# A change to a kernel

A Trainium2 kernel in raw Bass. Each change is traced through the code before it is run; then its result is given, and at the end why.

## The inputs

From the reference program:

~~~python
D_MODEL = 1024
BATCH = 1
SEQ = 1024
DEPTH = 2
DEC_BATCH = 8
DEC_SEQ = 16
PAST_LEN = 128
CHUNK = 64
Q_BLOCK = 128
N_MIXERS = 2
N_MLA = (DEPTH + 1) // 2
N_SB = DEPTH // 2
MLA_HEADS = 8
MLA_NOPE = 128
MLA_ROPE = 64
MLA_V = 128
MLA_Q_LORA = 512
MLA_KV_LORA = 256
MLA_IN = MLA_Q_LORA + MLA_KV_LORA + MLA_ROPE
ROPE_THETA = 10000.0
SB_HEADS = 16
SB_HEAD_DIM = 64
SB_WIDTH = SB_HEADS * SB_HEAD_DIM
D_FF = 4 * D_MODEL
EPS = 1e-6
kernel_name = 'hybrid_mla_stickbreaking_streaming_step'
_drawn_inputs = setup_inputs
def setup_inputs(seed: int = 0) -> dict:
    key = jax.random.key(seed)
    ks = jax.random.split(key, 24)
    f32 = jnp.float32
    def w(k, shape, fan_in):
        return jax.random.normal(k, shape, f32) * (fan_in ** -0.5)
    def gain(k, shape):
        return 1.0 + 0.1 * jax.random.normal(k, shape, f32)
    return {
        'x_prompt': jax.random.normal(ks[0], (BATCH, SEQ, D_MODEL), f32),
        'x_sample': jax.random.normal(ks[1], (DEC_BATCH, DEC_SEQ, D_MODEL), f32),
        'cache_mla_ckv': jax.random.normal(ks[2], (N_MLA, DEC_BATCH, PAST_LEN, MLA_KV_LORA), f32),
        'cache_mla_krope': jax.random.normal(ks[3], (N_MLA, DEC_BATCH, PAST_LEN, MLA_ROPE), f32),
        'cache_sb_k': jax.random.normal(ks[4], (N_SB, DEC_BATCH, PAST_LEN, SB_HEADS, SB_HEAD_DIM), f32),
        'cache_sb_v': jax.random.normal(ks[5], (N_SB, DEC_BATCH, PAST_LEN, SB_HEADS, SB_HEAD_DIM), f32),
        'norm_mix': gain(ks[6], (DEPTH, D_MODEL)),
        'norm_mlp': gain(ks[7], (DEPTH, D_MODEL)),
        'norm_final': gain(ks[8], (D_MODEL,)),
        'mla_w_in': w(ks[9], (N_MLA, D_MODEL, MLA_IN), D_MODEL),
        'mla_g_q': gain(ks[10], (N_MLA, MLA_Q_LORA)),
        'mla_w_qb': w(ks[11], (N_MLA, MLA_Q_LORA, MLA_HEADS * (MLA_NOPE + MLA_ROPE)), MLA_Q_LORA),
        'mla_g_kv': gain(ks[12], (N_MLA, MLA_KV_LORA)),
        'mla_w_kvb': w(ks[13], (N_MLA, MLA_KV_LORA, MLA_HEADS * (MLA_NOPE + MLA_V)), MLA_KV_LORA),
        'mla_w_o': w(ks[14], (N_MLA, MLA_HEADS * MLA_V, D_MODEL), MLA_HEADS * MLA_V),
        'sb_w_in': w(ks[15], (N_SB, D_MODEL, 3 * SB_WIDTH), D_MODEL),
        'sb_w_o': w(ks[16], (N_SB, SB_WIDTH, D_MODEL), SB_WIDTH),
        'mlp_w_up': w(ks[17], (DEPTH, D_MODEL, D_FF), D_MODEL),
        'mlp_w_down': w(ks[18], (DEPTH, D_FF, D_MODEL), D_FF),
    }
def setup_inputs(seed=0):
    import zlib
    import numpy as np
    out = dict(_drawn_inputs(seed))
    spreads = {}
    factors = {'mla_g_q': 3.319}
    for name, (base, spread) in spreads.items():
        noise = np.random.default_rng([zlib.crc32(name.encode()), seed]).standard_normal(out[name].shape)
        drawn = base * np.exp(spread * noise) if base else spread * noise
        out[name] = __import__('jax').numpy.asarray(drawn.astype(out[name].dtype))
    for name, factor in factors.items():
        out[name] = (out[name] * factor).astype(out[name].dtype)
    return out
~~~

## The kernel

This version passes the check below. Parts that the changes do not touch are left out, as marked.

~~~python
from contextlib import ExitStack
import numpy as np
import concourse.bass as bass
from concourse import mybir
F32 = mybir.dt.float32
F32R = mybir.dt.float32r
BF16 = mybir.dt.bfloat16
ACT = mybir.ActivationFunctionType
ALU = mybir.AluOpType
AX = mybir.AxisListType
P = 128
D_MODEL = 1024
KT = D_MODEL // P
SEQ = 1024
DEC_BATCH, DEC_SEQ, PAST = 8, 16, 128
NPT = SEQ // P
NT = NPT + 1
TOK = NT * P
HEADS, NOPE, ROPE, VDIM = 8, 128, 64, 128
# ... lines 20 to 22 left out
SB_HEADS, SB_DIM = 16, 64
D_FF = 4 * D_MODEL
# ... lines 25 to 31 left out
GQ = 2 * P
# ... lines 33 to 44 left out
        self.sem, self.credit = nc.alloc_semaphore(name), credit
    def start(self, engine):
        engine.sem_inc(self.sem, self.credit)
    def wait(self, engine, count):
        engine.wait_ge(self.sem, count + self.credit)
def mla_input_stage(nc, io, scratch, raw):
    with nc.cleanup_on_exit(), ExitStack() as ctx:
        def sb(name, shape, dt=F32):
            return ctx.enter_context(nc.sbuf_tensor(name, shape, dt))
# ... lines 54 to 81 left out
        half = sb("a_half", [P, 1])
        bank = ctx.enter_context(nc.psum_tensor("a_ps", [P, 8, 512], F32))
# ... lines 84 to 90 left out
        ident = io["ident"]
# ... lines 92 to 101 left out
        def _(sp):
# ... lines 103 to 132 left out
            def store(t):
                sp.wait_ge(s["a_ckv"], t + 1)
                c_out = io["new_p_ckv"][0, 0, t * P:(t + 1) * P, :] if t < NPT else \
                    io["new_s_ckv"][0].rearrange("b s d -> (b s) d")
                sp.dma_start(c_out, ckv[t % 2][:]).then_inc(s[f"a_st{t % 2}"], 16)
                sp.wait_ge(s["a_kr"], t + 1)
                k_out = io["new_p_krope"][0, 0, t * P:(t + 1) * P, :] if t < NPT else \
                    io["new_s_krope"][0].rearrange("b s d -> (b s) d")
                sp.dma_start(k_out, kr[t % 2][:, 0:ROPE]).then_inc(s[f"a_st{t % 2}"], 16)
# ... lines 142 to 251 left out
        def _(dve):
# ... lines 253 to 264 left out
            def latents_lo(t):
                cols = slice(t * P, (t + 1) * P)
# ... lines 267 to 408 left out
def score_columns(q):
    used = (q + 1) * P
    keys = max(used, 2 * P)
# ... lines 412 to 424 left out
STEPS = 2 * NPT
T_TASKS = tasks_before(STEPS)
GROUPS = STEPS // 2
def raw_weights(nc, ctx):
    return [ctx.enter_context(nc.sbuf_tensor(f"raw_{n}", shape, F32)) for n, shape in (
# ... lines 430 to 436 left out
def mla_attention_stage(nc, io, scratch, raw):
    PAIRS = HEADS // 2
# ... lines 439 to 443 left out
    with nc.cleanup_on_exit(), ExitStack() as ctx:
        def sb(name, shape, dt=F32):
            return ctx.enter_context(nc.sbuf_tensor(name, shape, dt))
# ... lines 447 to 457 left out
        bank = ctx.enter_context(nc.psum_tensor("b_ps", [P, 8, 512], F32))
        score = [bank[:, 2 * u:2 * u + 2, :].rearrange("p b c -> p (b c)") for u in range(2)]
        cqT, ckvT, krT, ident = io["cqT"], io["ckvT"], io["krT"], io["ident"]
        def signal(name, credit=0):
            return Signal(nc, name, credit)
# ... lines 463 to 467 left out
        s_done = signal("b_s")
# ... lines 469 to 471 left out
        t_done, t_hi, t_lo = signal("b_t"), signal("b_t_hi"), signal("b_t_lo", 3)
        zero_done = signal("b_zero")
        pv_done, o_done = signal("b_pv", 2), signal("b_o", 1)
        o_out = [signal(f"b_o_out{u}", 16) for u in range(2)]
        def task_bank(m):
            return bank[:, 4 + m % 3, :]
# ... lines 478 to 485 left out
        def _(sp):
# ... lines 487 to 491 left out
            def store(i, g):
                o_done.wait(sp, i * GROUPS + g + 1)
                cols = slice((g % 4) * GQ, (g % 4 + 1) * GQ)
                sp.dma_start(scratch["oT"][2 * i + g // 4, :, cols], o_st[g % 2][:]).then_inc(
                    o_out[g % 2].sem, 16)
# ... lines 497 to 520 left out
        def _(act):
            exp_done.start(act)
            o_done.start(act)
            def project_hi(i, n):
                proj.wait(act, PROJ * i + n + 1)
                ps = project_bank(n)
# ... lines 527 to 589 left out
        def _(dve):
# ... lines 591 to 596 left out
            def project_lo(i, n):
# ... lines 598 to 600 left out
                ps = project_bank(n)
# ... lines 602 to 667 left out
        def _(pe):
            proj.start(pe)
            pv_done.start(pe)
            def project(i, n, first=False):
# ... lines 672 to 675 left out
                ps = project_bank(n)
# ... lines 677 to 694 left out
            def body(i, is_last):
                def scores(n):
# ... lines 697 to 700 left out
                    for at, width, key in chunks:
                        out = score[n % 2][:, at:at + width]
                        keys = slice(key, key + width)
# ... lines 704 to 720 left out
                def values(g):
# ... lines 722 to 757 left out
def mla_sample_stage(nc, io, scratch):
    assert (PAST + DEC_SEQ - 1) // CHUNK <= PAST // CHUNK
    with nc.cleanup_on_exit(), ExitStack() as ctx:
        def sb(name, shape, dt=F32):
            return ctx.enter_context(nc.sbuf_tensor(name, shape, dt))
        def signal(name, credit=0):
            return Signal(nc, name, credit)
# ... lines 765 to 778 left out
        bank = ctx.enter_context(nc.psum_tensor("c_ps", [P, 8, 512], F32))
        q_smp, ckvT, krT, ident = io["q_smp"], io["ckvT"], io["krT"], io["ident"]
# ... lines 781 to 785 left out
        s_done, nmax, nbias, exp_done = (signal(f"c_{n}") for n in ("s", "nm", "nb", "e"))
        recip, normed, t_done, t_out = (signal(f"c_{n}") for n in ("rc", "nd", "t", "to"))
        pv_done, lat_out, o_done, o_out, stored = (signal(f"c_{n}") for n in ("pv", "lo", "o", "oo", "st"))
        block = ctx.enter_context(nc.Block())
        @block.sync
        def _(sp):
            for j in range(4):
                cols = slice(2 * j * (NOPE + VDIM), 2 * (j + 1) * (NOPE + VDIM))
# ... lines 794 to 857 left out
        def _(dve):
# ... lines 859 to 861 left out
            def new_keys(b):
                cols = slice(SEQ + b * DEC_SEQ, SEQ + (b + 1) * DEC_SEQ)
# ... lines 864 to 888 left out
        def _(pe):
# ... lines 890 to 904 left out
            def keys(b):
# ... lines 906 to 928 left out
            def values(b):
# ... lines 930 to 963 left out
class NormToFeatures:
    def __init__(self, nc, ctx, name, x, gain, xn, junk, h_t, bank, ident):
        self.x, self.gain, self.xn, self.junk, self.h_t, self.bank = x, gain, xn, junk, h_t, bank
        self.ident = ident
        self.stat = ctx.enter_context(nc.sbuf_tensor(f"{name}_stat", [P, NT, 3], F32))
        self.half = ctx.enter_context(nc.sbuf_tensor(f"{name}_half", [P, 1], F32))
# ... lines 970 to 1016 left out
def tokens_split(nc, ctx, name):
    hi = ctx.enter_context(nc.sbuf_tensor(f"{name}_h", [P, KT, TOK], F32R))
    with nc.sbuf_tensor(f"{name}_raw", [P, KT, TOK], F32) as raw:
        pass
    return raw, (hi, ctx.enter_context(nc.sbuf_tensor(f"{name}_l", [P, KT, TOK], F32R)))
def output_and_mlp_stage(nc, io, scratch, layer, w_o, load_x, tokens, next_gain):
    final = layer == 1
    CH = 4
    CHUNKS = D_FF // (CH * P)
    GROUP = TOK // 3
# ... lines 1027 to 1031 left out
    with nc.cleanup_on_exit(), ExitStack() as ctx:
        name = f"m{layer}"
        def sb(n, shape, dt=F32, stack=ctx):
            return stack.enter_context(nc.sbuf_tensor(f"{name}_{n}", shape, dt))
        def signal(n, credit=0):
            return Signal(nc, f"{name}_{n}", credit)
# ... lines 1038 to 1061 left out
        bank = ctx.enter_context(nc.psum_tensor(f"{name}_ps", [P, 8, 512], F32))
# ... lines 1063 to 1080 left out
        def _(sp):
# ... lines 1082 to 1092 left out
            if load_x:
                rows = io["x_prompt"][0].rearrange("(t p) d -> p t d", p=P)
# ... lines 1095 to 1105 left out
            def body(c, last):
# ... lines 1107 to 1115 left out
                if final:
                    for t in range(NT):
                        norm_2.normed.wait(sp, t + 1)
                        rows = io["y_prompt"][0, t * P:(t + 1) * P, :] if t < NPT else \
                            io["y_sample"].rearrange("b s d -> (b s) d")
                        sp.dma_start(rows, xn[t % 2][:]).then_inc(y_out[t % 2].sem, 16)
# ... lines 1122 to 1125 left out
        def _(act):
            relu_done.start(act)
            def output_hi(t):
                g = [a <= t < b for a, b in O_PIECES].index(True)
                cols = slice(t * P, (t + 1) * P)
                o_in[g].wait(act, 16)
                act.copy(h_t[0][:, :, cols], o_raw[:, :, cols]).then_inc(o_hi.sem, 1)
            for k in range(KT):
                w_in[k].wait(act, 16)
                act.copy(w_o_t[k][1][0][:], w_o_t[k][0][:]).then_inc(w_hi.sem, 1)
# ... lines 1136 to 1146 left out
            def body(c, last):
                def up_split(j):
                    up_in.wait(act, 16 * (CH * c + j + 1))
                    up_done.wait(act, 3 * (CH * c + j) - 3)
                    act.copy(w_up[j % 2][0][:], up_raw[:]).then_inc(up_hi.sem, 1)
                up_split(0)
                up_split(1)
                for j in range(CH):
                    dn_in.wait(act, 16 * (CH * c + j + 1))
                    dn_done.wait(act, DOWN + DOWN * c)
                    act.copy(w_dn[j][0][:], dn_raw[:]).then_inc(dn_hi.sem, 1)
# ... lines 1158 to 1207 left out
        def _(dve):
# ... lines 1209 to 1211 left out
            def add(t, half, count):
                n = HALVES * t + half
                dn_done.wait(dve, count + n + 1)
                cols = slice(half * 512, (half + 1) * 512)
                dve.tensor_tensor(x[:, t, cols], bank[:, 4 + n % 3, :], x[:, t, cols], ALU.add).then_inc(
# ... lines 1217 to 1241 left out
            def body(c, last):
                for n in range(12):
                    j, g = n // 3, n % 3
                    cols = slice(g * GROUP, (g + 1) * GROUP)
# ... lines 1246 to 1265 left out
        def _(pe):
            up_done.start(pe)
            dn_done.start(pe)
            def down(t, half, w, weights, count, ready=None):
                n = HALVES * t + half
                added.wait(pe, count + n - 2)
# ... lines 1272 to 1278 left out
            for t in range(NT):
                o_lo.wait(pe, t + 1)
                for half in range(HALVES):
                    down(t, half, h_t, [w for _, w in w_o_t], 0,
                         (lambda k: w_lo[k % 2].wait(pe, k // 2 + 1)) if t == half == 0 else None)
# ... lines 1284 to 1311 left out
def sb_operands(nc, ctx, name):
    q = ctx.enter_context(nc.sbuf_tensor(f"{name}_q", [P, 2, SEQ], F32R))
    k = [ctx.enter_context(nc.sbuf_tensor(f"{name}_k{s}", [P, 2, SEQ], F32R)) for s in "hl"]
    return q, k, ctx.enter_context(nc.sbuf_tensor(f"{name}_v", [P, NPT, 2 * SB_DIM], F32))
QK_LOADS = 12
def load_queries_keys(sp, scratch, operands, p, done):
    q, k, _ = operands
    for a in range(2):
        dims = slice(a * SB_DIM, (a + 1) * SB_DIM)
        for s in range(2):
            rows = slice(s * SB_DIM, (s + 1) * SB_DIM)
            sp.dma_start(f32(q[rows, a, :]), scratch["sb_q"][bass.ds(p, 1), s, dims, 0:SEQ].rearrange(
                "o c t -> (o c) t")).then_inc(done, 16)
            for twice in range(2):
                rows = slice(twice * SB_DIM, (twice + 1) * SB_DIM)
                sp.dma_start(f32(k[s][rows, a, :]), scratch["sb_k"][bass.ds(p, 1), s, dims, :].rearrange(
                    "o c t -> (o c) t")).then_inc(done, 16)
def load_values(sp, io, operands, p, done):
    sp.dma_start(operands[2][:], io["new_p_sb_v"][0, 0].rearrange("(t p) h c -> p t (h c)", p=P)[
        :, :, bass.ds(p * 2 * SB_DIM, 2 * SB_DIM)]).then_inc(done, 16)
def sb_input_stage(nc, io, scratch, h_t, sample):
    WIDTH = 512
# ... lines 1334 to 1336 left out
    COLS = TOK // 3
    TASKS = []
# ... lines 1339 to 1356 left out
    def count(test, n, slot=None):
        return sum(test(m) for m in range(max(n, 0)) if slot is None or m % 3 == slot)
    def halves_stored(m):
        return to_halves(m) or turned(m)
    with nc.cleanup_on_exit(), ExitStack() as ctx:
        def sb(name, shape, dt=F32, stack=ctx):
            return stack.enter_context(nc.sbuf_tensor(name, shape, dt))
        def signal(name, credit=0):
            return Signal(nc, name, credit)
# ... lines 1366 to 1369 left out
        for u in range(2 * PIECES):
# ... lines 1371 to 1373 left out
            with nc.sbuf_tensor(f"d_w{u}raw", [P, 2, WIDTH], F32) as raw:
# ... lines 1375 to 1378 left out
        bank = ctx.enter_context(nc.psum_tensor("d_ps", [P, 8, 512], F32))
        w_in = [signal(f"d_w_in{u}") for u in range(2 * PIECES)]
        w_hi, w_lo = signal("d_w_hi"), [signal("d_wlo_dve"), signal("d_wlo_pool")]
        done, rows_out, smp_out = signal("d_done"), signal("d_rows_out"), signal("d_smp_out")
# ... lines 1383 to 1387 left out
        def task_bank(n):
            return bank[:, 4 + n % 4, :]
# ... lines 1390 to 1397 left out
        def _(sp):
# ... lines 1399 to 1404 left out
            def store_rows(n):
                kind, g, t = TASKS[n]
                cols = slice((g % 2) * WIDTH, (g % 2 + 1) * WIDTH)
                rows = io[f"new_{'s' if t == NPT else 'p'}_sb_{kind}"][0].rearrange("b s h c -> (b s) (h c)")
                at = 0 if t == NPT else t * P
                rows_out.wait(sp, count(to_rows, n + 1))
                sp.dma_start(rows[at:at + P, cols], rows_st[n % 3][:]).then_inc(rows_stored[n % 3].sem, 16)
# ... lines 1412 to 1425 left out
            for n in range(N):
# ... lines 1427 to 1429 left out
                if to_halves(n):
                    lo_out.wait(sp, count(to_halves, n + 1))
                    store_halves(n)
                if n >= 1 and turned(n - 1):
                    kt_lo.wait(sp, count(turned, n))
# ... lines 1435 to 1438 left out
                if n == PRELOAD_AT:
                    for u in range(3):
                        half_stored[u].wait(sp, 32 * count(halves_stored, LAST, u))
                        rows_stored[u].wait(sp, 16 * count(to_rows, LAST, u))
                    done.wait(sp, LAST)
                    load_queries_keys(sp, scratch, first_pair, 0, first_in.sem)
                    load_values(sp, io, first_pair, 0, first_in.sem)
            for u in range(3):
                rows_stored[u].wait(sp, 16 * count(to_rows, N, u))
                half_stored[u].wait(sp, 32 * count(halves_stored, N, u))
            first_in.wait(sp, 16 * (QK_LOADS + 1))
        @block.scalar
        def _(act):
            def weights_hi(piece):
                w_in[piece % (2 * PIECES)].wait(act, 16 * (piece // (2 * PIECES) + 1))
                raw, hi, _ = w[piece % (2 * PIECES)]
                act.copy(hi[:], raw[:]).then_inc(w_hi.sem, 1)
            def turned_hi(n):
# ... lines 1457 to 1464 left out
                half_stored[n % 3].wait(act, 32 * count(halves_stored, n, n % 3))
                act.copy(half_st[n % 3][0][:], turn_bank(m)).then_inc(kt_hi.sem, 1)
            for piece in range(PIECES):
                weights_hi(piece)
            for n in range(N):
# ... lines 1470 to 1474 left out
                if to_halves(n):
                    half_stored[n % 3].wait(act, 32 * count(halves_stored, n, n % 3))
                    act.copy(half_st[n % 3][0][:, 0:COLS], task_bank(n)[:, 0:COLS]).then_inc(hi_out.sem, 1)
                if to_sample(n):
                    act.copy(q_smp[:, PAIRS_W * g + t // 3, :], task_bank(n)[:, COLS - P:COLS]).then_inc(
                        smp_out.sem, 1)
                if to_rows(n):
                    rows_stored[n % 3].wait(act, 16 * count(to_rows, n, n % 3))
                    act.copy(rows_st[n % 3][:], task_bank(n)).then_inc(rows_out.sem, 1)
# ... lines 1484 to 1496 left out
        def _(dve):
            for piece in range(0, PIECES, 2):
                weights_rest(dve, piece)
            for n in range(N):
                kind, g, t = TASKS[n]
                hi, lo = (x[:, 0:COLS] for x in half_st[n % 3])
                if to_halves(n):
                    hi_out.wait(dve, count(to_halves, n + 1))
                    if to_sample(n):
                        smp_out.wait(dve, count(to_sample, n + 1))
                    dve.tensor_tensor(lo, task_bank(n)[:, 0:lo.shape[1]], f32(hi), ALU.subtract).then_inc(
                        lo_out.sem, 1)
                if n >= 1 and turned(n - 1):
                    hi, lo = half_st[(n - 1) % 3]
                    kt_hi.wait(dve, count(turned, n))
# ... lines 1512 to 1514 left out
        def _(pe):
            def turn(n):
                m = n - K_FIRST
                rows_out.wait(pe, count(to_rows, n + 1))
                if m >= 2:
                    if turned(n - 2):
                        kt_lo.wait(pe, count(turned, n - 1))
                    else:
                        kt_smp.wait(pe, TASKS[n - 2][1] - 1)
# ... lines 1524 to 1527 left out
            for n in range(N):
                kind, g, t = TASKS[n]
                if n >= 4:
                    if to_halves(n - 4):
                        lo_out.wait(pe, count(to_halves, n - 3))
                    else:
                        rows_out.wait(pe, count(to_rows, n - 3))
                for k in range(KT):
# ... lines 1536 to 1539 left out
                    if kind == "q":
                        at, cols = (t // 3) * P, slice((t % 3) * COLS, (t % 3 + 1) * COLS)
# ... lines 1542 to 1550 left out
class SbSchedule:
    PAIRS = SB_HEADS // 2
    PAIR_STEPS = 2 * NPT
    STEPS = 2 * PAIR_STEPS
    UNITS, GROUPS = STEPS // 2, STEPS // 4
# ... lines 1556 to 1559 left out
    SAMPLE_STEPS = 4
# ... lines 1561 to 1568 left out
    def chunks(cls, n):
        keys = max((cls.where(n)[2] + 1) * P, 2 * P)
# ... lines 1571 to 1586 left out
    def sample_task(cls, n):
# ... lines 1588 to 1590 left out
        return kind, f + cls.SAMPLE_STEPS * (n // cls.STEPS)
# ... lines 1592 to 1596 left out
    def before(cls, n):
# ... lines 1598 to 1602 left out
    def count(cls, m, *wanted):
        kinds = cls.kinds()
        bodies, rest = divmod(m, len(kinds))
        return bodies * sum(k in wanted for k in kinds) + sum(k in wanted for k in kinds[:rest])
# ... lines 1607 to 1610 left out
    def task_of(cls, kind, f):
        return cls.before(cls.step_of(kind, f) + 1) - 1
def sb_attention_stage(nc, io, scratch, first_pair, sample):
    S = SbSchedule
    BODIES = S.PAIRS // 2
    TASKS = S.before(S.STEPS)
    TURNS = [2 * 2 * NPT, 2 * NPT]
    HALF = S.PAIRS // 2
    ROWS = 2 * DEC_SEQ
    SMP = slice(SEQ, TOK)
    with nc.cleanup_on_exit(), ExitStack() as ctx:
        def sb(name, shape, dt=F32):
            return ctx.enter_context(nc.sbuf_tensor(name, shape, dt))
        def signal(name, credit=0):
            return Signal(nc, name, credit)
# ... lines 1626 to 1634 stand in the diff
        rest = [sb(f"e_r{u}", [P, SEQ + 1]) for u in range(2)]
        o_st = [sb(f"e_o{u}", [P, GQ]) for u in range(2)]
        zero = sb("e_zero", [P, 1])
        by_batch = [x[:].rearrange("p a (b q) -> p a b q", b=DEC_BATCH) for x in sample]
        q_mask = sb("e_qmask", [P, HALF, 2])
        q_z = [sb(f"e_qz{u}", [P, HALF, 2, DEC_SEQ]) for u in range(2)]
        keysT = [sb(f"e_kT{u}", [P, HALF, KEYS]) for u in range(2)]
        keep_s = sb("e_us", [P, KEYS])
# ... lines 1643 to 1648 stand in the diff
        qk_in, v_in = signal("e_qk_in"), signal("e_v_in")
        s_done = signal("e_s")
        kept, taken = signal("e_kept"), signal("e_taken")
# ... lines 1652 to 1662 stand in the diff
            used = (S.where(n)[2] + 1) * P
            c = S.chunks_before(n)
            return [(c + j, key, min(width, used - key), bank[:, (c + j) % 4, 0:width])
                    for j, (key, width) in enumerate(S.chunks(n))]
        def take(n):
            q, c = S.where(n)[2], S.chunks_before(n) % S.TAKE
            first = c * 512 + (P if q == 4 else 0)
            return take_ring[:, first:first + (q + 1) * P]
        def slot(m):
            m %= TASKS
            return m % 3 if m < TASKS - 1 else 1
        def task_bank(m):
            return bank[:, 4 + slot(m), :]
        def emptied(pe, i, m):
            before = next(b for b in range(m - 1, m - 6, -1) if slot(b) == slot(m))
            kind = S.kinds()[before % TASKS]
            if kind == "prompt":
# ... lines 1680 to 1686 stand in the diff
            return next(j for n in range(S.STEPS) for j in range(len(S.tasks(n))) if S.before(n) + j == m % TASKS)
        def copies(m, u):
            bodies, rest = divmod(m, TASKS)
            return bodies * TURNS[u] + sum(
                S.tasks(n)[j][0] == "prompt" and j == u and S.before(n) + j < rest
                for n in range(S.STEPS) for j in range(len(S.tasks(n))))
        def copied(engine, i, kind, f):
            smp_out.wait(engine, 3 * S.SAMPLE_STEPS * i + S.count(
                S.before(S.STEPS * (f // S.SAMPLE_STEPS)) + S.task_of(kind, f % S.SAMPLE_STEPS) + 1,
                "keys", "scores", "turn"))
        def batch(i, f):
            return 2 * i + f // 2
        def turned_rows(n, task):
            s0, at = task[0][1], (n % 2) * P
# ... lines 1701 to 1706 stand in the diff
            body(BODIES - 1, True)
        block = ctx.enter_context(nc.Block())
        @block.sync
        def _(sp):
            def store(i, g):
                o_done.wait(sp, S.GROUPS * i + g + 1)
# ... lines 1713 to 1749 stand in the diff
            sp.sem_inc(v_in.sem, 16)
# ... lines 1751 to 1757 stand in the diff
                x.wait(sp, 16 * BODIES * S.GROUPS // 2)
            smp_stored.wait(sp, 16)
        @block.scalar
        def _(act):
            o_done.start(act)
            smp_out.start(act)
            t_out[0].start(act)
            def weights(i, n, piece):
                c, key, used, z = pieces(n)[piece]
                if c >= S.TAKE or n >= S.AHEAD + S.OUTPUT_LAG:
                    t_done.wait(act, TASKS * i + S.turned_by(c - S.TAKE))
                s_done.wait(act, CHUNKS * i + c + 1)
# ... lines 1770 to 1772 left out
            def sample(i, kind, f, ps):
                if kind == "keys":
                    act.copy(keysT[f % 2][:, :, 0:PAST], ps.rearrange("p (a c) -> p a c", a=HALF)).then_inc(
                        smp_out.sem, 1)
                elif kind == "scores":
                    scanned_s.wait(act, S.SAMPLE_STEPS * i + f)
                    act.activation(keep_s[:], ps[:, 0:KEYS], ACT.Sigmoid, scale=-SB_SCALE).then_inc(kept_s.sem, 1)
                    act.activation(take_s[f % 2][:], ps[:, 0:KEYS], ACT.Sigmoid, scale=SB_SCALE).then_inc(
                        smp_out.sem, 1)
                elif kind == "turn":
                    act.copy(wT[:, 0, :], ps[:, 0:P]).then_inc(turned_s.sem, 1)
                    act.copy(wT[0:DEC_SEQ, 1, :], ps[0:DEC_SEQ, P:2 * P]).then_inc(smp_out.sem, 1)
            def transposed(i, n, j):
                kind, task = S.tasks(n)[j]
                m = S.before(n) + j
                if kind == "values" or kind == "prompt" and j == 1:
                    return
                t_done.wait(act, TASKS * i + m + 1)
                if kind != "prompt":
                    sample(i, kind, task, task_bank(m))
                    return
                pv_done.wait(act, S.GROUPS * i + n // 4 - 1)
                act.copy(turned_rows(n, task), turned_in(m, task)).then_inc(t_out[0].sem, 1)
            def output(i, g):
                pv_done.wait(act, S.GROUPS * i + g + 1)
                o_out[g % 2].wait(act, 16 * (S.GROUPS // 2 * i + g // 2))
                act.copy(o_st[g % 2][:], bank[:, 7, 0:GQ]).then_inc(o_done.sem, 1)
# ... lines 1800 to 1807 left out
                    if n % 4 == 3:
                        output(i, n // 4)
                    if not (last and n + S.OUTPUT_LAG >= S.STEPS):
                        step(i, n + S.OUTPUT_LAG, last)
            const_done.wait(act, 4)
            for n in range(S.AHEAD):
                for j in range(len(S.chunks(n))):
                    weights(0, n, j)
# ... lines 1816 to 1821 stand in the diff
            weighted_s.start(pool)
            def queries(i, f):
                b, half = batch(i, f), slice(f % 2 * HALF, (f % 2 + 1) * HALF)
                shape = [P, HALF, 2, DEC_SEQ]
                pool.tensor_tensor(
                    q_z[f % 2][:],
                    by_batch[0][:, half, b, :].rearrange("p c (o q) -> p c o q", o=1).broadcast_to(shape),
                    q_mask[:].rearrange("p c (r o) -> p c r o", o=1).broadcast_to(shape),
                    ALU.mult).then_inc(queries_set.sem, 1)
                pool.tensor_copy(keysT[f % 2][:, :, PAST:KEYS], by_batch[1][:, half, b, :]).then_inc(new_set.sem, 1)
            def weigh_sample(i, f):
                scanned_s.wait(pool, S.SAMPLE_STEPS * i + f + 1)
# ... lines 1834 to 1836 left out
            def weigh(i, n):
                used = (S.where(n)[2] + 1) * P
                scanned.wait(pool, CHUNKS * i + S.chunks_before(n + 1))
                taken.wait(pool, CHUNKS * i + S.chunks_before(n + 1))
# ... lines 1841 to 1843 left out
            def body(i, last):
                for n in range(S.STEPS):
                    if not (last and n + S.AHEAD >= S.STEPS):
                        weigh(i, n + S.AHEAD)
                    for f in range(S.SAMPLE_STEPS):
                        if n == S.step_of("scores", f) + 2:
                            weigh_sample(i, f)
                    for f in range(S.SAMPLE_STEPS):
                        if n == S.step_of("keys", f):
# ... lines 1853 to 1855 left out
            for a in range(2):
                pool.memset(q_mask[a * SB_DIM:(a + 1) * SB_DIM, :, a:a + 1], 1.0).then_inc(mask_done.sem, 1)
# ... lines 1858 to 1862 left out
        def _(dve):
            scanned.start(dve)
            scanned_s.start(dve)
            smp_o.start(dve)
# ... lines 1867 to 1874 left out
            def transposed(i, n):
                kind, task = S.tasks(n)[1]
                m = S.before(n) + 1
                t_done.wait(dve, TASKS * i + m + 1)
                pv_done.wait(dve, S.GROUPS * i + n // 4 - 1)
                dve.tensor_copy(turned_rows(n, task), turned_in(m, task)).then_inc(t_out[1].sem, 1)
            def scan(i, n, piece):
# ... lines 1882 to 1884 left out
                kept.wait(dve, CHUNKS * i + c + 1)
                at, start = SEQ - total + key, 1.0
                if key + used < total:
                    scanned.wait(dve, CHUNKS * i + c)
                    start = rest[n % 2][:, at + used:at + used + 1]
                dve.tensor_tensor_scan(rest[n % 2][:, at:at + used][:, ::-1], keep[:, 0:used][:, ::-1],
                                       zero[:].broadcast_to([P, used]), start, ALU.mult, ALU.add).then_inc(
                                           scanned.sem, 1)
            def scan_sample(i, f):
                kept_s.wait(dve, S.SAMPLE_STEPS * i + f + 1)
                weighted_s.wait(dve, S.SAMPLE_STEPS * i + f)
# ... lines 1896 to 1914 stand in the diff
                        sample_outputs(i, n - 1)
                    for j in range(2):
                        if j < len(S.chunks(n + S.AHEAD)) and not (last and n + S.AHEAD >= S.STEPS):
                            scan(i, n + S.AHEAD, j)
                        if j == 0 and S.tasks(n)[1:] and S.tasks(n)[1][0] == "prompt":
                            transposed(i, n)
                    for f in range(S.SAMPLE_STEPS):
                        if n == S.step_of("scores", f) + 1:
                            scan_sample(i, f)
            for n in range(S.AHEAD):
# ... lines 1925 to 1930 stand in the diff
            t_done.start(pe)
            ident = io["ident"]
            def scores(i, n, piece):
                pair, a, q = S.where(n)
                if n % S.PAIR_STEPS == 0:
                    qk_in.wait(pe, 16 * QK_LOADS * (2 * i + n // S.PAIR_STEPS + 1))
                c, key, used, z = pieces(n)[piece]
                scanned.wait(pe, CHUNKS * i + c - 3)
                masked = key + used == (q + 1) * P
                for k in k_tt[pair]:
                    last = pe.matmul(z, q_st[pair][:, a, q * P:(q + 1) * P], k[:, a, key:key + z.shape[1]],
                                     start=k is k_tt[pair][0], stop=k is k_tt[pair][1] and not masked)
                if masked:
                    last = pe.matmul(z[:, used - P:used], io["ident16"][:], io["causal_mask"][:, 0:P],
# ... lines 1945 to 1953 stand in the diff
                new_set.wait(pe, S.SAMPLE_STEPS * i + f + 1)
                copied(pe, i, "keys", f)
                z = ps[:, 0:KEYS]
                for c in range(HALF):
                    pe.matmul(z[c * ROWS:(c + 1) * ROWS, :], q_z[f % 2][:, c, :, :].rearrange("p r q -> p (r q)"),
                              keysT[f % 2][:, c, :], start=True, stop=False)
                pe.matmul(z[:, PAST:KEYS], io["ident16"][:], io["causal_mask"][:, P:P + DEC_SEQ],
                          start=False, stop=True).then_inc(t_done.sem, 1)
            def sample_turn(i, f, ps):
                weighted_s.wait(pe, S.SAMPLE_STEPS * i + f + 1)
                pe.transpose(ps[:, 0:P], take_s[f % 2][:, 0:PAST], ident[:])
# ... lines 1965 to 1977 stand in the diff
                m = S.before(n) + j
                emptied(pe, i, m)
                if kind != "prompt":
                    SAMPLE[kind](i, task, task_bank(m))
                    return
                weighted.wait(pe, S.STEPS * i + n + 1)
                for c, (k, _) in enumerate(task):
                    t = pe.transpose(task_bank(m)[:, c * P:(c + 1) * P], take(n)[:, k * P:(k + 1) * P], ident[:])
                t.then_inc(t_done.sem, 1)
            def values(i, g, quarter):
                pair, last_q = g // (S.GROUPS // 2), 2 * (g % 4) + 1
                order = [(last_q, 0)] + [(k, k + 1) for k in range(last_q)]
                if quarter == 0:
                    for u in range(2):
                        t_out[u].wait(pe, TURNS[u] * i + copies(S.before(4 * g + 4), u))
                    if g % (S.GROUPS // 2) == 0:
                        v_in.wait(pe, 16 * (2 * i + pair + 1))
                    o_done.wait(pe, S.GROUPS * i + g)
                for k, slot in order[len(order) * quarter // 4:len(order) * (quarter + 1) // 4]:
                    for a in range(2):
                        rows = slice(a * SB_DIM, (a + 1) * SB_DIM)
                        done = pe.matmul(bank[rows, 7, 0:GQ], v[pair][:, k, rows], pt[2 * (g % 2) + a][:, slot, :],
                                         start=k == last_q, stop=k == last_q - 1)
                if quarter == 3:
                    done.then_inc(pv_done.sem, 1)
            def step(i, n, last, values_of=None):
                for j in range(3):
# ... lines 2005 to 2008 left out
                    if j == 0 and values_of is not None:
                        values(i, values_of // 4, values_of % 4)
            def body(i, last):
                for n in range(S.STEPS):
                    step(i, n + S.VALUES_LAG, last, n)
            const_done.wait(pe, 8)
            for n in range(S.AHEAD):
                for j in range(len(S.chunks(n))):
                    scores(0, n, j)
# ... lines 2018 to 2023 stand in the diff
    with ExitStack() as ctx:
        def sb(name, shape, dt=F32):
            return ctx.enter_context(nc.sbuf_tensor(name, shape, dt))
        io["ident"] = sb("ident", [P, P])
        io["ident16"] = sb("ident16", [P, P], BF16)
        io["chunk_mask"] = sb("chunk_mask", [P, P], BF16)
        io["causal_mask"] = sb("causal_mask", [P, P + DEC_SEQ], BF16)
        scratch = {
            "qr": nc.dram_tensor("scratch_qr", (HEADS, P, TOK), F32, kind="Internal").ap(),
            "oT": nc.dram_tensor("scratch_oT", (KT, P, TOK), F32, kind="Internal").ap(),
        }
        for name, shape in (("sb_q", (SB_HEADS // 2, 2, P, TOK)), ("sb_k", (SB_HEADS // 2, 2, P, SEQ))):
            scratch[name] = nc.dram_tensor(f"scratch_{name}", shape, F32, kind="Internal").ap()
        with ExitStack() as mla:
            io["cqT"] = [mla.enter_context(nc.sbuf_tensor(f"cqT{s}", [P, QT, TOK], F32R)) for s in "hl"]
            io["ckvT"] = [mla.enter_context(nc.sbuf_tensor(f"ckvT{s}", [P, CT, TOK], F32R)) for s in "hl"]
            io["krT"] = [mla.enter_context(nc.sbuf_tensor(f"krT{s}", [P, TOK], F32R)) for s in "hl"]
            raw = raw_weights(nc, mla)
            mla_input_stage(nc, io, scratch, raw)
            io["q_smp"] = mla.enter_context(nc.sbuf_tensor("q_smp", [P, HEADS, P], F32))
            mla_attention_stage(nc, io, scratch, raw)
            mla_sample_stage(nc, io, scratch)
        io["x"] = sb("x", [P, NT, D_MODEL])
        with ExitStack() as first:
            tokens = tokens_split(nc, first, "h0")
            output_and_mlp_stage(nc, io, scratch, 0, io["mla_w_o"][0], True, tokens, io["norm_mix"][1:2, :])
            with ExitStack() as heads:
                sample = sample_rows(nc, heads, "d")
                first_pair = sb_input_stage(nc, io, scratch, tokens[1], sample)
        sb_attention_stage(nc, io, scratch, first_pair, sample)
        tokens = tokens_split(nc, ctx, "h1")
        output_and_mlp_stage(nc, io, scratch, 1, io["sb_w_o"][0], False, tokens,
                             io["norm_final"].rearrange("(o d) -> o d", o=1))
_INS = ["x_prompt", "x_sample", "cache_mla_ckv", "cache_mla_krope", "cache_sb_k", "cache_sb_v",
        "norm_mix", "norm_mlp", "norm_final", "mla_w_in", "mla_g_q", "mla_w_qb", "mla_g_kv",
        "mla_w_kvb", "mla_w_o", "sb_w_in", "sb_w_o", "mlp_w_up", "mlp_w_down"]
_OUTS = [("y_prompt", (1, SEQ, D_MODEL)), ("y_sample", (DEC_BATCH, DEC_SEQ, D_MODEL)),
         ("new_p_ckv", (1, 1, SEQ, KV_LORA)), ("new_p_krope", (1, 1, SEQ, ROPE)),
         ("new_p_sb_k", (1, 1, SEQ, SB_HEADS, SB_DIM)), ("new_p_sb_v", (1, 1, SEQ, SB_HEADS, SB_DIM)),
         ("new_s_ckv", (1, DEC_BATCH, DEC_SEQ, KV_LORA)), ("new_s_krope", (1, DEC_BATCH, DEC_SEQ, ROPE)),
         ("new_s_sb_k", (1, DEC_BATCH, DEC_SEQ, SB_HEADS, SB_DIM)),
         ("new_s_sb_v", (1, DEC_BATCH, DEC_SEQ, SB_HEADS, SB_DIM))]
def shape_constants():
    half = ROPE // 2
# ... lines 2068 to 2088 left out
    arrays, io = {}, {}
# ... lines 2090 to 2095 left out
        io[name] = nc.dram_tensor(name, shape, F32, kind="ExternalOutput").ap()
# ... lines 2097 to 2099 left out
~~~

## The check

Each version is built for the chip and then run in the instruction-level simulator with its race detector on. The run must end, and the outputs must be finite and agree with the reference within bounds. A version can fail by a data race, a semaphore race, a deadlock, NaN or inf, wrong values, a read of memory that it has not written, or a refusal by the build. The simulator fills memory that was never written with NaN and refuses most reads of bytes that still belong to an earlier tile.

## Change 1, to the kernel above

~~~diff
--- before.py
+++ after.py
@@ -1626,9 +1626,9 @@
         operands = [first_pair, sb_operands(nc, ctx, "e_second")]
         q_st, k_tt, v = zip(*operands)
         pt = [sb(f"e_pt{u}", [P, NPT, GQ]) for u in range(4)]
-        cache_k = sb("e_ck", [P, S.PAIRS, P])
-        cache_v = sb("e_cv", [P, S.PAIRS, P])
-        new_v = sb("e_nv", [DEC_SEQ, S.PAIRS, P])
+        cache_k = [sb(f"e_ck{u}", [P, S.PAIRS, P]) for u in range(2)]
+        cache_v = [sb(f"e_cv{u}", [P, HALF, P]) for u in range(2)]
+        new_v = [sb(f"e_nv{u}", [DEC_SEQ, HALF, P]) for u in range(2)]
         sample_rows(nc, ctx, "e")
         sb_operands(nc, ctx, "e_first")
         take_ring = sb("e_b", [P, S.TAKE * 512])
@@ -1643,6 +1643,7 @@
         take_s = [sb(f"e_bs{u}", [P, KEYS]) for u in range(2)]
         rest_s = sb("e_rs", [P, KEYS + 1])
         wT = sb("e_wT", [P, 2, P])
+        o_rows = sb("e_orows", [P, DEC_BATCH, 2, P])
         o_smp = sb("e_osmp", [P, S.PAIRS, DEC_BATCH, DEC_SEQ])
         bank = ctx.enter_context(nc.psum_tensor("e_ps", [P, 8, 512], F32))
         CHUNKS = S.chunks_before(S.STEPS)
@@ -1652,11 +1653,12 @@
         scanned, weighted = signal("e_scan", 4), signal("e_weighted", 2)
         t_done, t_out = signal("e_t", 4), [signal("e_t_act", 2), signal("e_t_dve", 2)]
         pv_done, o_done = signal("e_pv", 2), signal("e_o", 1)
-        ck_in, cv_in = signal("e_ck_in"), signal("e_cv_in")
+        ck_in, cv_in = [[signal(f"e_c{x}_in{u}") for u in range(2)] for x in "kv"]
         mask_done, queries_set, new_set = signal("e_qmask"), signal("e_qset"), signal("e_nset")
-        smp_out, smp_o = signal("e_smp_out", 1), signal("e_smp_o", 2)
+        smp_out, smp_o = signal("e_smp_out", 1), signal("e_smp_o", 1)
         kept_s, scanned_s, weighted_s = signal("e_kept_s"), signal("e_scan_s", 1), signal("e_weighted_s", 1)
         turned_s, smp_stored = signal("e_turned_s"), signal("e_smp_st")
+        rows_turned, rows_out = signal("e_rows_turned"), signal("e_rows_out")
         const_done = signal("e_const")
         o_out = [signal(f"e_o_out{u}", 16) for u in range(2)]
         def pieces(n):
@@ -1680,7 +1682,7 @@
                 u = copier(before)
                 t_out[u].wait(pe, TURNS[u] * i + copies(before + 1, u))
             elif kind == "values":
-                smp_o.wait(pe, 2 * (S.SAMPLE_STEPS * i + S.count(before + 1, "values")))
+                smp_o.wait(pe, S.SAMPLE_STEPS * i + S.count(before + 1, "values"))
             else:
                 smp_out.wait(pe, 3 * S.SAMPLE_STEPS * i + S.count(before + 1, "keys", "scores", "turn"))
         def copier(m):
@@ -1701,6 +1703,11 @@
             return pt[n // 2 % 4][:, s0:s0 + len(task), at:at + P]
         def turned_in(m, task):
             return task_bank(m)[:, 0:len(task) * P].rearrange("p (s c) -> p s c", c=P)
+        def sample_half(u):
+            b = slice(u * DEC_BATCH // 2, (u + 1) * DEC_BATCH // 2)
+            return o_smp[:, :, b, :].rearrange("p a b q -> p b a q")
+        def sample_turned(u):
+            return bank[:, u, :].rearrange("p (b a q) -> p b a q", b=DEC_BATCH // 2, q=DEC_SEQ)
         def bodies(engine, body):
             with engine.Fori(0, BODIES - 1) as i:
                 body(i, False)
@@ -1713,37 +1720,56 @@
                 cols = slice((g % 4) * GQ, (g % 4 + 1) * GQ)
                 sp.dma_start(scratch["oT"][2 * i + g // 4, :, cols], o_st[g % 2][:]).then_inc(
                     o_out[g % 2].sem, 16)
-            def load_cache_k(i, f, b):
-                if f is not None:
-                    t_done.wait(sp, TASKS * i + S.task_of("keys", f) + 1)
-                sp.dma_start(cache_k[:].rearrange("p a c -> p (a c)"), io["cache_sb_k"][
-                    0, bass.ds(b, 1)].rearrange("o s h c -> (o s) (h c)")).then_inc(ck_in.sem, 16)
-            def load_cache_v(i, f, b):
-                if f is not None:
-                    t_done.wait(sp, TASKS * i + S.task_of("values", f) + 1)
-                sp.dma_start(cache_v[:].rearrange("p a c -> p (a c)"), io["cache_sb_v"][
-                    0, bass.ds(b, 1)].rearrange("o s h c -> (o s) (h c)")).then_inc(cv_in.sem, 16)
-                sp.dma_start(new_v[:].rearrange("p a c -> p (a c)"), io["new_s_sb_v"][
-                    0, bass.ds(b, 1)].rearrange("o s h c -> (o s) (h c)")).then_inc(cv_in.sem, 16)
+            def load_cache_k(u, b):
+                sp.dma_start(cache_k[u][:].rearrange("p a c -> p (a c)"), io["cache_sb_k"][
+                    0, bass.ds(b, 1)].rearrange("o s h c -> (o s) (h c)")).then_inc(ck_in[u].sem, 16)
+            def load_cache_v(u, b):
+                heads = slice(u * 2 * HALF, (u + 1) * 2 * HALF)
+                sp.dma_start(cache_v[u][:].rearrange("p a c -> p (a c)"), io["cache_sb_v"][
+                    0, bass.ds(b, 1), :, heads].rearrange("o s h c -> (o s) (h c)")).then_inc(cv_in[u].sem, 16)
+                sp.dma_start(new_v[u][:].rearrange("p a c -> p (a c)"), io["new_s_sb_v"][
+                    0, bass.ds(b, 1), :, heads].rearrange("o s h c -> (o s) (h c)")).then_inc(cv_in[u].sem, 16)
+            def next_keys(i, u):
+                t_done.wait(sp, TASKS * i + S.task_of("keys", 2 * u + 1) + 1)
+                load_cache_k(u, 2 * i + 2 + u)
+            def next_values(i, f):
+                t_done.wait(sp, TASKS * i + S.task_of("values", f) + 1)
+                load_cache_v(f % 2, 2 * i + f // 2 + 1)
+            def next_pair(i, pair):
+                s_done.wait(sp, CHUNKS * i + CHUNKS // 2 * (pair + 1))
+                load_queries_keys(sp, scratch, operands[pair], 2 * i + pair + 2, qk_in.sem)
+            def next_pair_values(i, pair):
+                pv_done.wait(sp, S.GROUPS * i + S.GROUPS // 2 * (pair + 1))
+                load_values(sp, io, operands[pair], 2 * i + pair + 2, v_in.sem)
             def body(i, last):
-                load_cache_k(i, 1, 2 * i + 1)
-                for pair in range(2):
-                    for g in range(4):
-                        if g == 2 and not last:
-                            s_done.wait(sp, CHUNKS * i + CHUNKS // 2 * (pair + 1))
-                            load_queries_keys(sp, scratch, operands[pair], 2 * i + pair + 2, qk_in.sem)
-                        if pair == 0 and g == 2 and not last:
-                            load_cache_k(i, 3, 2 * i + 2)
-                        if pair == 1 and g == 1:
-                            load_cache_v(i, 1, 2 * i + 1)
-                        store(i, 4 * pair + g)
-                    if not last:
-                        pv_done.wait(sp, S.GROUPS * i + S.GROUPS // 2 * (pair + 1))
-                        load_values(sp, io, operands[pair], 2 * i + pair + 2, v_in.sem)
                 if not last:
-                    load_cache_v(i, 3, 2 * i + 2)
-            load_cache_k(0, None, 0)
-            load_cache_v(0, None, 0)
+                    next_keys(i, 0)
+                store(i, 0)
+                if not last:
+                    next_keys(i, 1)
+                    next_pair(i, 0)
+                store(i, 1)
+                next_values(i, 0)
+                store(i, 2)
+                next_values(i, 1)
+                store(i, 3)
+                if not last:
+                    next_pair_values(i, 0)
+                store(i, 4)
+                if not last:
+                    next_values(i, 2)
+                    next_pair(i, 1)
+                store(i, 5)
+                if not last:
+                    next_values(i, 3)
+                store(i, 6)
+                store(i, 7)
+                if not last:
+                    next_pair_values(i, 1)
+            load_cache_k(0, 0)
+            for u in range(2):
+                load_cache_v(u, 0)
+            load_cache_k(1, 1)
             for x in o_out:
                 x.start(sp)
             sp.sem_inc(qk_in.sem, 16 * QK_LOADS)
@@ -1751,7 +1777,7 @@
             load_queries_keys(sp, scratch, operands[1], 1, qk_in.sem)
             load_values(sp, io, operands[1], 1, v_in.sem)
             bodies(sp, body)
-            smp_o.wait(sp, 2 * S.SAMPLE_STEPS * BODIES)
+            rows_out.wait(sp, 2)
             sp.dma_start(scratch["oT"][:, :, SMP].rearrange("h p c -> p h c"),
                          o_smp[:].rearrange("p a b q -> p a (b q)")).then_inc(smp_stored.sem, 16)
             for x in o_out:
@@ -1816,6 +1842,8 @@
             for n in range(S.OUTPUT_LAG):
                 step(0, n, False)
             bodies(act, body)
+            rows_turned.wait(act, 2)
+            act.copy(sample_half(1), sample_turned(1)).then_inc(rows_out.sem, 1)
         @block.gpsimd
         def _(pool):
             weighted.start(pool)
@@ -1896,19 +1924,13 @@
                 dve.tensor_tensor_scan(rest_s[:, 0:KEYS][:, ::-1], keep_s[:][:, ::-1],
                                        zero[:].broadcast_to([P, KEYS]), 1.0, ALU.mult, ALU.add).then_inc(
                                            scanned_s.sem, 1)
-            def output_sample(i, f, ps):
-                for a in range(2):
-                    rows = slice(a * SB_DIM, (a + 1) * SB_DIM)
-                    dve.tensor_copy(
-                        o_smp[rows, f % 2 * HALF:(f % 2 + 1) * HALF, batch(i, f), :],
-                        ps[rows, 0:HALF * ROWS].rearrange("p (c i q) -> p c i q", c=HALF, i=2)[
-                            :, :, a, :]).then_inc(smp_o.sem, 1)
             def sample_outputs(i, n):
                 for j, (kind, task) in enumerate(S.tasks(n)):
                     m = S.before(n) + j
                     if kind == "values":
                         t_done.wait(dve, TASKS * i + m + 1)
-                        output_sample(i, task, task_bank(m))
+                        dve.tensor_copy(o_rows[:, batch(i, task), task % 2, :], task_bank(m)[:, 0:P]).then_inc(
+                            smp_o.sem, 1)
             def body(i, last):
                 for n in range(S.STEPS):
                     if n:
@@ -1925,6 +1947,8 @@
                 for j in range(len(S.chunks(n))):
                     scan(0, n, j)
             bodies(dve, body)
+            rows_turned.wait(dve, 1)
+            dve.tensor_copy(sample_half(0), sample_turned(0)).then_inc(rows_out.sem, 1)
         @block.tensor
         def _(pe):
             pv_done.start(pe)
@@ -1945,9 +1969,10 @@
                                      start=False, stop=True)
                 last.then_inc(s_done.sem, 1)
             def sample_keys(i, f, ps):
-                ck_in.wait(pe, 16 * (batch(i, f) + 1))
+                ck_in[f // 2 % 2].wait(pe, 16 * (i + f // 4 + 1))
                 for c in range(HALF):
-                    last = pe.transpose(ps[:, c * P:(c + 1) * P], cache_k[:, f % 2 * HALF + c, :], ident[:])
+                    last = pe.transpose(ps[:, c * P:(c + 1) * P], cache_k[f // 2 % 2][:, f % 2 * HALF + c, :],
+                                        ident[:])
                 last.then_inc(t_done.sem, 1)
             def sample_scores(i, f, ps):
                 queries_set.wait(pe, S.SAMPLE_STEPS * i + f + 1)
@@ -1965,13 +1990,27 @@
                 pe.transpose(ps[0:DEC_SEQ, P:2 * P], take_s[f % 2][:, PAST:KEYS], ident[:]).then_inc(t_done.sem, 1)
             def sample_values(i, f, ps):
                 copied(pe, i, "turn", f)
-                cv_in.wait(pe, 32 * (batch(i, f) + 1))
+                cv_in[f % 2].wait(pe, 32 * (2 * i + f // 2 + 1))
+                rows = [slice(c * ROWS, (c + 1) * ROWS) for c in range(HALF)]
                 for c in range(HALF):
-                    pair, cols = f % 2 * HALF + c, slice(c * ROWS, (c + 1) * ROWS)
-                    pe.matmul(ps[:, cols], cache_v[:, pair, :], wT[:, 0, cols], start=True, stop=False)
-                    last = pe.matmul(ps[:, cols], new_v[:, pair, :], wT[0:DEC_SEQ, 1, cols],
+                    pe.matmul(ps[rows[c], 0:P], wT[:, 0, rows[c]], cache_v[f % 2][:, c, :], start=True, stop=False)
+                for c in range(HALF):
+                    last = pe.matmul(ps[rows[c], 0:P], wT[0:DEC_SEQ, 1, rows[c]], new_v[f % 2][:, c, :],
                                      start=False, stop=True)
                 last.then_inc(t_done.sem, 1)
+            def turn_rows(u):
+                smp_o.wait(pe, S.SAMPLE_STEPS * BODIES)
+                scanned.wait(pe, CHUNKS * BODIES)
+                columns = ident[:].rearrange("p (c a q) -> p c a q", a=2, q=DEC_SEQ)
+                out = sample_turned(u)
+                for b in range(DEC_BATCH // 2):
+                    for half in range(2):
+                        for a in range(2):
+                            rows = slice(a * SB_DIM, (a + 1) * SB_DIM)
+                            last = pe.matmul(out[rows, b, half * HALF:(half + 1) * HALF, :],
+                                             o_rows[:, u * DEC_BATCH // 2 + b, half, rows], columns[:, :, a, :],
+                                             start=True, stop=True)
+                last.then_inc(rows_turned.sem, 1)
             SAMPLE = {"keys": sample_keys, "scores": sample_scores, "turn": sample_turn, "values": sample_values}
             def turn(i, n, j):
                 kind, task = S.tasks(n)[j]
@@ -2018,6 +2057,8 @@
             for n in range(S.VALUES_LAG):
                 step(0, n, False)
             bodies(pe, body)
+            for u in range(2):
+                turn_rows(u)
 def sample_rows(nc, ctx, name):
     return [ctx.enter_context(nc.sbuf_tensor(f"{name}_smp_{x}", [P, SB_HEADS // 2, P], F32)) for x in "qk"]
 def build(nc, io):
~~~

### Trace

1. Hunks in order.
- Buffers: `cache_k` becomes two full [P, 8, P] tiles. `cache_v` becomes two [P, 4, P] tiles and `new_v` two [16, 4, P] tiles. All are allocated before `sample_rows(nc, ctx, "e")` and `sb_operands(nc, ctx, "e_first")`. `o_rows` [P, 8, 2, P] is new, before `o_smp`.
- Signals: `ck_in` and `cv_in` become pairs, `smp_o` credit goes 2 to 1, and `rows_turned` and `rows_out` are new. `emptied` counts one `smp_o` per values task.
- `sample_half` and `sample_turned` are new views of `o_smp` and of banks 0 and 1.
- SP: loads are split by slot and the body is reordered. The final wait moves to `rows_out`.
- ACT and DVE: one final evacuation each. DVE's per-task copy goes to `o_rows`.
- PE: keys read the slot `f // 2 % 2`, the values matmul is turned round (rows out), and `turn_rows` is added.

2. Values matmul. Output `ps[rows[c], 0:P]` has start partitions 0, 32, 64, 96, with M=32 and N=128. Each c has its own quadrant, and the Trainium skill says a `first_mm` clears bits only over the bank and the quadrants written. Four starts followed by four accumulations in different quadrants therefore do not erase one another. The second product has K=16: `wT[0:DEC_SEQ, 1, ...]` against `new_v`'s 16 rows. Shapes agree.

3. Slot counts. Keys: f=0,1 wait `ck_in[0]` at 16*(i+1), f=2,3 wait `ck_in[1]` at 16*(i+1). The prelude loads batch 0 and batch 1, and `next_keys(i, u)` brings 2i+2+u after `task_of("keys", 2u+1)`, so the numbers match for i=0, 1 and the last body (3). Values: `cv_in[f % 2]` at 32*(2i + f//2 + 1). For i=0: f=0,1 want 32, f=2,3 want 64. `next_values(0, 0)` and `(0, 1)` supply the 64, `(0, 2)` and `(0, 3)` supply 96 for i=1. In the last body only f=0,1 run, giving batch 7. Each reload follows the `t_done` of its reader, so no wait can be met by a later load.

4. `smp_o` with credit 1: for a values slot reused in `emptied`, SAMPLE_STEPS*i plus the count of values tasks through `before`, one increment per DVE copy. This is consistent. `turn_rows` waits 16 for all copies.

5. `turn_rows` writes banks 0 and 1, which scores use. It waits `scanned` for CHUNKS*4. ACT's read of each score piece that raises `taken` is reached through `weigh`'s `taken.wait`, then `weighted`, then PE's own transposes and later `t_out` waits, before the end. Selection: `columns[:, :, a, :]` picks identity columns for (c, q) at fixed a, moving size 64. Weights are 64 columns, and out is at partitions 0 or 64. Per bank, 4*8*16 = 512 fp32, exactly one bank. DVE evacuates bank 0 while PE fills bank 1, and ACT takes bank 1 after count 2. `rows_out` reaches 2 before the store. Sound.

6. SP order. The stores and loads now interleave with `t_done` waits. The step positions of keys and values tasks are in lines left out, so a hang cannot be shown from what is printed.

7. Aliasing. `sb_attention_stage` gets `first_pair` and `sample`, handles made inside contexts that have already closed (`heads`, `first`). What protects their bytes? Only the unnamed `sample_rows(nc, ctx, "e")` and `sb_operands(nc, ctx, "e_first")`, whose results are dropped: they reserve space. That works only if the offset from the end of `x` is the same in both places. `tokens_split` relies on the same stack reuse: `raw` is released and `_l` takes its place.

8. Offset of `d_smp_q`, in bytes per partition after `x`. `h0_h` is 8*1152*4 = 36864 and `h0_l` is 36864, so `sample` starts at 73728. Its q part occupies 73728 to 77824 and its k part 77824 to 81920.

9. Attention stage before the change: `e_second` is 8192 + 2*8192 + 4096 = 28672. `e_pt` is 4*8*256*4 = 32768, total 61440. `e_ck`, `e_cv` and `e_nv` are 4096 each (a 16-partition tile still takes its bytes on all partitions). Total 73728: the reservation falls exactly on `sample`.

10. After the change: `e_ck0` and `e_ck1` take 8192, to 69632. `e_cv0` and `e_cv1` take 4096, to 73728. `e_nv0` is 73728 to 75776 and `e_nv1` is 75776 to 77824. The reservation `e_smp` now begins at 77824. So the two `new_v` tiles lie on `d_smp_q`, which no longer has cover. Does the code read that q part? `by_batch` is built from `sample`, and `queries` reads `by_batch[0][:, half, b, :]` on all 128 partitions, for every batch until the last body. Partitions 0 to 15 are shared with the DMA writes into `new_v`.

11. Is any order present? The prelude runs `load_cache_v(u, 0)` on SP with no wait, writing `new_v[u]`. The only wait on `cv_in` is PE's in `sample_values`. For f=0, `sample_values` follows the turn and the scores, and `sample_scores` waits `queries_set`, which the Pool read itself raises. So the first Pool read comes ahead of anything that depends on those loads, and nothing printed orders it against them. Three Pool lines at the call of `queries` are left out, but no printed `cv_in` wait stands outside PE. Later `next_values` loads overwrite the same bytes again while batches 2 to 7 still need them; even with an order, feature rows 0 to 15 of q would hold values of `new_v`, giving wrong scores.

12. The k part at 77824 now lies under `e_smp`, which nobody writes. `first_pair`, if it follows `sample` directly at 81920, ends at 110592, inside the reservation that ends at 114688. Only q is hit. Growth from `e_ck` and `o_rows` is 12288 bytes; the stage's total cannot be formed because `S.TAKE` is left out.

13. Ranking. The overlap is fixed by the allocation sizes. The unordered prelude DMA write against Pool's read of the old q rows is met first, in body 0, and should be reported as a data race. Wrong values of `y_sample` would follow if it were not. The PSUM and semaphore rewiring look sound, so the forecast is a race.

Verdict before the run: it fails with a data race (chance of passing: 6 in 100).

### Result

The version read memory that it had not written, or went out of bounds.

~~~text
RuntimeError: Attempt to read data for sbuf tensor d_smp_q (id: 141) accessed memory that's potentially conflicting with
  - e_nv0 (line 1623, 
~~~

## Trying a fix

Step 10 found this fault: its arithmetic puts `e_nv0` on the q part of `sample`, the `d_smp_q` named in the message, whose list is cut after `e_nv0`. Step 12 puts `e_nv1` there too. The repair must start the unnamed reservations at 73728 again; allocating both `new_v` tiles after them does so.

~~~diff
--- before.py
+++ after.py
@@ -1629,7 +1629,7 @@
         cache_k = [sb(f"e_ck{u}", [P, S.PAIRS, P]) for u in range(2)]
         cache_v = [sb(f"e_cv{u}", [P, HALF, P]) for u in range(2)]
-        new_v = [sb(f"e_nv{u}", [DEC_SEQ, HALF, P]) for u in range(2)]
         sample_rows(nc, ctx, "e")
         sb_operands(nc, ctx, "e_first")
+        new_v = [sb(f"e_nv{u}", [DEC_SEQ, HALF, P]) for u in range(2)]
         take_ring = sb("e_b", [P, S.TAKE * 512])
         rest = [sb(f"e_r{u}", [P, SEQ + 1]) for u in range(2)]
~~~

The tiles before the reservations again total 73728 bytes per partition, so `sample` and the first pair are covered as in the passing version. Only the order of allocation changes, so the space total stays that of a version that reached the simulator. The main risk is a fault that the first one hid: the new order of waits in the SP body may deadlock, since the step positions are left out, or the rewired sample values may be wrong. A pass is the likelier outcome. Chance of passing: 82 in 100.

The patched version passed the check.

The pass confirms the moved `new_v` allocation as a cure: the reservations cover `sample` again, and no wait or load is added. The wait order that the forecast feared, a guess at left-out step positions, ended without deadlock. One attribution is false: `e_nv1` is placed by step 10 ("the two `new_v` tiles"), while step 12 treats the k part. The match still rests on hand-kept sizes. The patched version was not run on a chip.

## Why change 1 failed

The rule comes from the check and the message: most reads through an old handle are refused where another tile has since written the bytes. Before the change `e_ck`, `e_cv` and `e_nv` filled the space so that the nameless `sample_rows(nc, ctx, "e")` began exactly where `sample` did. The resized tiles ahead of it came to 4096 bytes more, so it began that much too late and the two `new_v` tiles took the q part. A chip would be harmed too (not run): the `new_v` DMAs overwrite partitions 0 to 15 of q rows that later batches still read.

The trace in hindsight. Steps 7 to 10 reached the cause. Step 13 went wrong: "The unordered prelude DMA write against Pool's read of the old q rows is met first" took the missing order as the fault that would be reported. It did not test which complaint a read through a stale handle draws. The check states that the simulator "refuses most reads of bytes that still belong to an earlier tile", and the message shows the same kind of refusal for a read through an older handle.

The race of step 11 is the same overlap seen from another side, and the patched version does not have it. Step 12's remark on `first_pair` was properly conditional, since its allocation is not printed.

To carry over. When tiles are added, removed or resized ahead of a nameless allocation that only reserves space for older handles, add up the bytes before it in both versions. If an older handle is still read after a newer tile has been written on its bytes, and the bytes have not been written again through the older handle, expect the run to fail, by the refusal of the read, as here, or by a race report.
